# Kernel tail: the second expert contribution is summed on the TensorEngine in PSUM and the final LayerNorm is reordered

A Trainium2 kernel in raw Bass, reviewed for correctness before it was run.

## The reference

~~~python
import math
import jax, jax.numpy as jnp
from jax import lax
import numpy as np
D_MODEL = 1024
BATCH = 1
SEQ = 512
DEPTH = 1
DEC_BATCH = 8
DEC_SEQ = 4
PAST_LEN = 4096
PAGE_SIZE = 128
N_HEADS_M = 4
HEAD_DIM_M = 256
D_MLSTM = N_HEADS_M * HEAD_DIM_M
MLSTM_CHUNK = 64
POOL_WINDOWS = (2, 4, 8, 16)
N_POOL_GROUPS = 4
POOL_GROUP_DIM = 128
D_POOL = N_POOL_GROUPS * POOL_GROUP_DIM
POOL_BUF = 15
N_EXPERTS = 16
N_EXPERT_GROUPS = 4
EXPERTS_PER_GROUP = N_EXPERTS // N_EXPERT_GROUPS
TOP_K = 2
D_EXPERT = 512
N_IN = 4 * D_MLSTM + 2 * N_HEADS_M + D_POOL + 2 * D_MODEL
ALPHA = (2 * DEPTH) ** 0.25
BETA = (8 * DEPTH) ** -0.25
LN_EPS = 1e-5
kernel_name = "xlstm_pool_moe_hybrid_step"
def _layer_norm(x, g, b):
    xf = x.astype(jnp.float32)
    mu = jnp.mean(xf, -1, keepdims=True)
    var = jnp.mean(jnp.square(xf - mu), -1, keepdims=True)
    y = (xf - mu) * lax.rsqrt(var + LN_EPS) * g.astype(jnp.float32) + b.astype(jnp.float32)
    return y.astype(x.dtype)
def _mlstm_chunk(carry, inp):
    c_prev, n_prev, m_prev = carry
    q, k, v, li, lf = inp
    L = q.shape[2]
    b = jnp.cumsum(lf, axis=-1)
    causal = jnp.tril(jnp.ones((L, L), dtype=bool))
    d = jnp.where(causal, b[..., :, None] - b[..., None, :] + li[..., None, :], -jnp.inf)
    inter = b + m_prev[..., None]
    m_t = jnp.maximum(inter, jnp.max(d, -1))
    s_inter = jnp.exp(inter - m_t)
    qk = jnp.einsum('bhtd,bhsd->bhts', q, k) * jnp.exp(d - m_t[..., None])
    num = s_inter[..., None] * jnp.einsum('bhtd,bhde->bhte', q, c_prev) + jnp.einsum('bhts,bhse->bhte', qk, v)
    den = s_inter * jnp.einsum('bhtd,bhd->bht', q, n_prev) + jnp.sum(qk, -1)
    h = num / jnp.maximum(jnp.abs(den), jnp.exp(-m_t))[..., None]
    b_last = b[..., -1]
    d_last = b_last[..., None] - b + li
    inter_last = b_last + m_prev
    m_new = jnp.maximum(inter_last, jnp.max(d_last, -1))
    w_last = jnp.exp(d_last - m_new[..., None])
    s_last = jnp.exp(inter_last - m_new)
    c_new = s_last[..., None, None] * c_prev + jnp.einsum('bhs,bhsd,bhse->bhde', w_last, k, v)
    n_new = s_last[..., None] * n_prev + jnp.einsum('bhs,bhsd->bhd', w_last, k)
    return (c_new, n_new, m_new), h
def _to_chunks(a, n_chunks, chunk):
    a = jnp.moveaxis(a, 2, 1)
    a = a.reshape(a.shape[:2] + (n_chunks, chunk) + a.shape[3:])
    return jnp.moveaxis(a, 2, 0)
def _mlstm(q, k, v, li, lf, c0, n0, m0):
    B, T, H, _ = q.shape
    chunk = math.gcd(T, MLSTM_CHUNK)
    nc = T // chunk
    xs = (_to_chunks(q, nc, chunk), _to_chunks(k, nc, chunk), _to_chunks(v, nc, chunk),
          _to_chunks(li, nc, chunk), _to_chunks(lf, nc, chunk))
    (c1, n1, m1), h = lax.scan(_mlstm_chunk, (c0, n0, m0), xs)
    h = jnp.moveaxis(h, 0, 2).reshape(B, H, T, HEAD_DIM_M)
    return jnp.swapaxes(h, 1, 2), c1, n1, m1
def _causal_pool(u, buf, start):
    B, T, _ = u.shape
    ext = jnp.concatenate([buf.astype(jnp.float32), u.astype(jnp.float32)], axis=1)
    csum = jnp.concatenate([jnp.zeros((B, 1, D_POOL), jnp.float32), jnp.cumsum(ext, axis=1)], axis=1)
    uf = ext[:, POOL_BUF:]
    pos = start + jnp.arange(T)
    off = POOL_BUF + 1
    groups = []
    for g, w in enumerate(POOL_WINDOWS):
        sl = slice(g * POOL_GROUP_DIM, (g + 1) * POOL_GROUP_DIM)
        wsum = csum[:, off:off + T, sl] - csum[:, off - w:off - w + T, sl]
        cnt = jnp.minimum(pos + 1, w).astype(jnp.float32)
        groups.append(wsum / cnt[None, :, None] - uf[..., sl])
    return jnp.concatenate(groups, axis=-1), ext[:, -POOL_BUF:]
def _moe(x, w_router, b_router, w_e_gate, w_e_up, w_e_down):
    B, T, D = x.shape
    xt = x.reshape(B * T, D)
    probs = jax.nn.softmax((xt @ w_router).astype(jnp.float32) + b_router.astype(jnp.float32), axis=-1)
    gscore = jnp.sum(lax.top_k(probs.reshape(-1, N_EXPERT_GROUPS, EXPERTS_PER_GROUP), TOP_K)[0], -1)
    gsel = jnp.argmax(gscore, axis=-1)
    in_group = (jnp.arange(N_EXPERTS) // EXPERTS_PER_GROUP)[None, :] == gsel[:, None]
    vals, idx = lax.top_k(jnp.where(in_group, probs, -1.0), TOP_K)
    wts = vals / jnp.sum(vals, -1, keepdims=True)
    gate = jnp.sum(jax.nn.one_hot(idx, N_EXPERTS, dtype=jnp.float32) * wts[..., None], axis=1)
    h = jax.nn.silu(jnp.einsum('nd,edf->nef', xt, w_e_gate)) * jnp.einsum('nd,edf->nef', xt, w_e_up)
    h = h * gate[..., None].astype(h.dtype)
    return jnp.einsum('nef,efd->nd', h, w_e_down).reshape(B, T, D)
def _layer(x, c0, n0, m0, buf, start, w_in, b_gate, hn_gain, w_pool, pool_scale, w_proj_a, w_proj_b,
           w_out, ln1_g, ln1_b, ln2_g, ln2_b, w_router, b_router, w_e_gate, w_e_up, w_e_down):
    B, T, _ = x.shape
    f32 = jnp.float32
    z = x @ w_in
    cuts = [D_MLSTM, 2 * D_MLSTM, 3 * D_MLSTM, 4 * D_MLSTM, 4 * D_MLSTM + N_HEADS_M,
            4 * D_MLSTM + 2 * N_HEADS_M, 4 * D_MLSTM + 2 * N_HEADS_M + D_POOL,
            4 * D_MLSTM + 2 * N_HEADS_M + D_POOL + D_MODEL]
    q, k, v, o, gi, gf, u, ga, gb = jnp.split(z, cuts, axis=-1)
    q = q.astype(f32).reshape(B, T, N_HEADS_M, HEAD_DIM_M)
    k = k.astype(f32).reshape(B, T, N_HEADS_M, HEAD_DIM_M) * HEAD_DIM_M ** -0.5
    v = v.astype(f32).reshape(B, T, N_HEADS_M, HEAD_DIM_M)
    li = gi.astype(f32) + b_gate[:N_HEADS_M].astype(f32)
    lf = jax.nn.log_sigmoid(gf.astype(f32) + b_gate[N_HEADS_M:].astype(f32))
    h, c1, n1, m1 = _mlstm(q, k, v, li, lf, c0.astype(f32), n0.astype(f32), m0.astype(f32))
    mu = jnp.mean(h, -1, keepdims=True)
    var = jnp.mean(jnp.square(h - mu), -1, keepdims=True)
    h = (h - mu) * lax.rsqrt(var + LN_EPS) * hn_gain.astype(f32)
    y_a = (jax.nn.sigmoid(o) * h.reshape(B, T, D_MLSTM).astype(x.dtype)) @ w_proj_a
    pooled, buf_new = _causal_pool(u, buf, start)
    pooled = jnp.einsum('btgc,gce->btge', pooled.reshape(B, T, N_POOL_GROUPS, POOL_GROUP_DIM).astype(x.dtype), w_pool)
    y_b = (pooled.reshape(B, T, D_POOL) * pool_scale) @ w_proj_b
    mix = jax.nn.sigmoid(ga) * y_a + jax.nn.sigmoid(gb) * y_b
    x = _layer_norm(ALPHA * x + mix @ w_out, ln1_g, ln1_b)
    x = _layer_norm(ALPHA * x + _moe(x, w_router, b_router, w_e_gate, w_e_up, w_e_down), ln2_g, ln2_b)
    return x, c1, n1, m1, buf_new
def _trunk(x, c_all, n_all, m_all, buf_all, start, w_in, b_gate, hn_gain, w_pool, pool_scale, w_proj_a,
           w_proj_b, w_out, ln1_g, ln1_b, ln2_g, ln2_b, w_router, b_router, w_e_gate, w_e_up, w_e_down):
    cs, ns, ms, bs = [], [], [], []
    for l in range(DEPTH):
        x, c1, n1, m1, b1 = _layer(x, c_all[l], n_all[l], m_all[l], buf_all[l], start, w_in[l], b_gate[l],
                                   hn_gain[l], w_pool[l], pool_scale[l], w_proj_a[l], w_proj_b[l], w_out[l],
                                   ln1_g[l], ln1_b[l], ln2_g[l], ln2_b[l], w_router, b_router,
                                   w_e_gate[l], w_e_up[l], w_e_down[l])
        cs.append(c1)
        ns.append(n1)
        ms.append(m1)
        bs.append(b1)
    return x, jnp.stack(cs), jnp.stack(ns), jnp.stack(ms), jnp.stack(bs)
def setup_inputs(seed: int = 0) -> dict:
    key = jax.random.key(seed)
    ks = jax.random.split(key, 24)
    nrm = jax.random.normal
    H, dh = N_HEADS_M, HEAD_DIM_M
    forget_bias = jnp.linspace(3.0, 6.0, H)[None, :] + 0.1 * nrm(ks[7], (DEPTH, H))
    input_bias = 0.1 * nrm(ks[8], (DEPTH, H))
    return {
        "x_prompt": nrm(ks[0], (BATCH, SEQ, D_MODEL), jnp.float32),
        "x_sample": nrm(ks[1], (DEC_BATCH, DEC_SEQ, D_MODEL), jnp.float32),
        "state_C": nrm(ks[2], (DEPTH, DEC_BATCH, H, dh, dh), jnp.float32) * dh ** -0.5,
        "state_n": 0.5 * nrm(ks[3], (DEPTH, DEC_BATCH, H, dh), jnp.float32),
        "state_m": 0.5 * nrm(ks[4], (DEPTH, DEC_BATCH, H), jnp.float32),
        "state_pool": nrm(ks[5], (DEPTH, DEC_BATCH, POOL_BUF, D_POOL), jnp.float32),
        "w_in": nrm(ks[6], (DEPTH, D_MODEL, N_IN), jnp.float32) * D_MODEL ** -0.5,
        "b_gate": jnp.concatenate([input_bias, forget_bias], axis=-1).astype(jnp.float32),
        "hn_gain": 1.0 + 0.02 * nrm(ks[9], (DEPTH, H, dh), jnp.float32),
        "w_pool": nrm(ks[10], (DEPTH, N_POOL_GROUPS, POOL_GROUP_DIM, POOL_GROUP_DIM), jnp.float32) * POOL_GROUP_DIM ** -0.5,
        "pool_scale": 1.0 + 0.1 * nrm(ks[11], (DEPTH, D_POOL), jnp.float32),
        "w_proj_a": nrm(ks[12], (DEPTH, D_MLSTM, D_MODEL), jnp.float32) * D_MLSTM ** -0.5,
        "w_proj_b": nrm(ks[13], (DEPTH, D_POOL, D_MODEL), jnp.float32) * D_POOL ** -0.5,
        "w_out": nrm(ks[14], (DEPTH, D_MODEL, D_MODEL), jnp.float32) * (BETA * D_MODEL ** -0.5),
        "ln1_g": 1.0 + 0.02 * nrm(ks[15], (DEPTH, D_MODEL), jnp.float32),
        "ln1_b": 0.02 * nrm(ks[16], (DEPTH, D_MODEL), jnp.float32),
        "ln2_g": 1.0 + 0.02 * nrm(ks[17], (DEPTH, D_MODEL), jnp.float32),
        "ln2_b": 0.02 * nrm(ks[18], (DEPTH, D_MODEL), jnp.float32),
        "w_router": nrm(ks[19], (D_MODEL, N_EXPERTS), jnp.float32) * D_MODEL ** -0.5,
        "b_router": 0.01 * nrm(ks[20], (N_EXPERTS,), jnp.float32),
        "w_e_gate": nrm(ks[21], (DEPTH, N_EXPERTS, D_MODEL, D_EXPERT), jnp.float32) * D_MODEL ** -0.5,
        "w_e_up": nrm(ks[22], (DEPTH, N_EXPERTS, D_MODEL, D_EXPERT), jnp.float32) * D_MODEL ** -0.5,
        "w_e_down": nrm(ks[23], (DEPTH, N_EXPERTS, D_EXPERT, D_MODEL), jnp.float32) * (BETA * D_EXPERT ** -0.5),
    }
def reference(x_prompt, x_sample, state_C, state_n, state_m, state_pool, w_in, b_gate, hn_gain, w_pool,
              pool_scale, w_proj_a, w_proj_b, w_out, ln1_g, ln1_b, ln2_g, ln2_b, w_router, b_router,
              w_e_gate, w_e_up, w_e_down):
    f32 = jnp.float32
    bp = x_prompt.shape[0]
    c0 = jnp.zeros((DEPTH, bp, N_HEADS_M, HEAD_DIM_M, HEAD_DIM_M), f32)
    n0 = jnp.zeros((DEPTH, bp, N_HEADS_M, HEAD_DIM_M), f32)
    m0 = jnp.zeros((DEPTH, bp, N_HEADS_M), f32)
    buf0 = jnp.zeros((DEPTH, bp, POOL_BUF, D_POOL), f32)
    y_prompt, c_p, n_p, m_p, pool_p = _trunk(
        x_prompt, c0, n0, m0, buf0, 0, w_in, b_gate, hn_gain, w_pool, pool_scale, w_proj_a, w_proj_b,
        w_out, ln1_g, ln1_b, ln2_g, ln2_b, w_router, b_router, w_e_gate, w_e_up, w_e_down)
    y_sample, c_s, n_s, m_s, pool_s = _trunk(
        x_sample, state_C, state_n, state_m, state_pool, PAST_LEN, w_in, b_gate, hn_gain, w_pool, pool_scale,
        w_proj_a, w_proj_b, w_out, ln1_g, ln1_b, ln2_g, ln2_b, w_router, b_router, w_e_gate, w_e_up, w_e_down)
    return (y_prompt, y_sample,
            c_p.astype(state_C.dtype), n_p.astype(state_n.dtype), m_p.astype(state_m.dtype), pool_p.astype(state_pool.dtype),
            c_s.astype(state_C.dtype), n_s.astype(state_n.dtype), m_s.astype(state_m.dtype), pool_s.astype(state_pool.dtype))
_drawn_inputs = setup_inputs
def setup_inputs(seed=0):
    import zlib
    import numpy as np
    out = dict(_drawn_inputs(seed))
    spreads = {}
    factors = {}
    for name, (base, spread) in spreads.items():
        noise = np.random.default_rng([zlib.crc32(name.encode()), seed]).standard_normal(out[name].shape)
        drawn = base * np.exp(spread * noise) if base else spread * noise
        out[name] = __import__('jax').numpy.asarray(drawn.astype(out[name].dtype))
    for name, factor in factors.items():
        out[name] = (out[name] * factor).astype(out[name].dtype)
    return out
~~~

## The kernel before

This version passed the check below.

Parts that the change does not touch are left out, as marked.

~~~python
from contextlib import ExitStack
import concourse.bass as bass
from concourse import mybir
ALU = mybir.AluOpType
ACT = mybir.ActivationFunctionType
F32 = mybir.dt.float32
F32R = mybir.dt.float32r
BF16 = mybir.dt.bfloat16
I32 = mybir.dt.int32
U32 = mybir.dt.uint32
AX = mybir.AxisListType
P = 128
DM = 1024
SEQ, DB, DT = 512, 8, 4
NS = DB * DT
N = SEQ + NS
PT = SEQ // P
NT = PT + 1
HALF = N // 2
H, DH = 4, 256
NG, GD, BUF = 4, 128, 15
NE, EG, DE = 16, 4, 512
KT = DM // P
VW = DH + 2
ALPHA = 2.0 ** 0.25
EPS = 1e-5
FAR = -1e30
EXT = BUF + SEQ + DB * (BUF + DT)
XTRA = 8
ROWS = [P] * PT + [NS]
CONST = {}
# ... lines 32 to 39 left out
CW = _const_columns()
C_O, C_U, C_O3, C_GA0, C_PB, C_PA0, C_MIX, C_WO, C_MOE = 12, 15, 17, 18, 20, 22, 23, 32, 36
RAW_SLOTS, SPLIT_SLOTS, MOE_SLOTS, EXPERT_SLOTS = 3, 3, 6, 4
CHUNK = 2048
# ... lines 44 to 60 left out
Z = _wide_order()
J_WO = Z["WO", 0]
T_COL, T_SIL, T_N, T_HEAD, T_POOL, T_PREV, T_POUT, T_NOUT, T_LOGIT, T_POS = (
    0, 1, 2, 3, 51, 52, 53, 54, 55, 56)
T_PER_HEAD = 12
OH_FIRST = (0, 4, 10, NE)
H_PER_HEAD = 18
S_ROWS = NS // 4
class Steps:
# ... lines 70 to 77 left out
    def loop(self, turn, per):
        self.base, self.count, self.per, self.turn = self.base + self.count, 0, per, turn
    def end(self, turns):
        assert self.count == self.per, (self.count, self.per)
        self.base, self.count, self.per, self.turn = self.base + self.per * turns, 0, 0, 0
def build(nc, consts, x_prompt, x_sample, state_C, state_n, state_m, state_pool, w_in, b_gate, hn_gain, w_pool,
# ... lines 84 to 88 left out
    def sem(name):
        sems[name] = ctx.enter_context(nc.semaphore(name))
        return sems[name]
    x1_rows = nc.dram_tensor("x1_rows", [N, DM], F32).ap()
    y_slots = nc.dram_tensor("y_slots", [(NE + XTRA) * P, DM], F32).ap()
# ... lines 94 to 96 left out
    WIDTH = {F32: 4, F32R: 4, BF16: 2, I32: 4, U32: 4}
# ... lines 98 to 108 left out
    def region(nbytes):
        start = cursor[0]
        cursor[0] += nbytes
        return start
    def lay(start, end, *items):
        out = []
        for name, shape, dt in items:
# ... lines 116 to 119 left out
    cst = keep("cst", [P, CW])
    def const(name, rows=P):
        a, w = CONST[name]
        return cst[0:rows, a:a + w]
# ... lines 124 to 158 left out
    XW = KT * N + 96
# ... lines 160 to 165 left out
    XT_END, HT_END = r_xt + 2 * XW * 4, r1
# ... lines 167 to 188 left out
    pool_s = place("pool_s", [DB * BUF, NG * GD], F32, r_sg + 3 * N * 4)
    r_pool = r_moe
    r_mx = r_pool + 19584
    ext, pt = lay(r_pool, r_mx, ("ext", [P, NG, EXT], F32), ("pt", [P, NG, N], F32))
    sa, sbb = lay(r_mx, end, ("sa", [P, NG, EXT], F32), ("sbb", [P, NG - 1, EXT], F32))
    pbh = place("pbh", [P, NG, N], F32R, r_mx)
    pbl = place("pbl", [P, NG, N], F32R, r_mx + size([P, NG, EXT]))
    (po,) = lay(r_mx + size([P, NG, EXT]) + size([P, NG, N]), end, ("po", [P, NG, (DB + 1) * BUF], F32))
    (yb,) = lay(r_pool, r_mx, ("yb", [P, KT, N], F32))
    (mxl,) = lay(r_pool, r_mx, ("mxl", [P, XW], F32R))
    (mxh,) = lay(r_mx, end, ("mxh", [P, XW], F32R))
    (mxs,) = lay(r_pool + XW * 4, r_mx, ("mxs", [P, KT, NS], F32))
    x1, lng, lnb = lay(r_xt, XT_END, ("x1", [P, NT, DM], F32), ("lng", [P, DM], F32), ("lnb", [P, DM], F32))
    after_ln = r_xt + NT * DM * 4 + 2 * DM * 4
    hth, htl = lay(after_ln, XT_END, ("hth", [P, 4, P], F32R), ("htl", [P, 4, P], F32R))
    raw2 = place("raw2", [P, MOE_SLOTS, CHUNK], F32, r_ht)
    assert r_ht + MOE_SLOTS * CHUNK * 4 <= r_moe
    at_route = at_raw + 2 * CHUNK * 4
    x1t = [place(f"x1t{i}", [P, KT, P], F32, at_route + i * DM * 4) for i in range(2)]
    onehot, s1, selb = lay(at_route, at_route + CHUNK * 4, ("onehot", [P, NT, 6, P], BF16), ("s1", [P, NT, NE], F32),
                           ("selb", [P, NT, NE], BF16))
    rsm, rk, before_b, ones_b, gates_ab, dest_f, dx, cnt_v, ovf, incl, obase, zero16, idx_f, ovx, tok_bf, dest_i, idx_i, idx_c, ctl = lay(
        after_ln + 2 * size([P, 4, P]), XT_END, ("rsm", [P, 6, NT * EG], F32), ("rk", [P, NT, NE], F32),
        ("before_b", [P, P], BF16), ("ones_b", [P, P], BF16), ("gates_ab", [P, 2, NT], F32), ("dest_f", [P, 2, NT], F32),
        ("dx", [P, 2, NT], F32), ("cnt_v", [P, NE], F32), ("ovf", [P, NE], F32), ("incl", [P, NE], F32),
        ("obase", [P, NE], F32), ("zero16", [P, NE], F32), ("idx_f", [P, 2 * NE], F32), ("ovx", [P, XTRA, NE], F32),
        ("tok_bf", [P, NT * 2], BF16), ("dest_i", [P, 2, NT], I32), ("idx_i", [P, NE], I32), ("idx_c", [P, 1], I32),
        ("ctl", [P, XTRA + 1], I32))
    xg0, xg1, xgh0, xgh1, xgl0, xgl1, gs, hs, ys0, ys1, oh2 = lay(
        r_moe, end, ("xg0", [P, DM], F32), ("xg1", [P, DM], F32), ("xgh0", [P, KT, P], F32R),
        ("xgh1", [P, KT, P], F32R), ("xgl0", [P, KT, P], F32R), ("xgl1", [P, KT, P], F32R), ("gs", [P, DE], F32),
        ("hs", [P, DE], F32), ("ys0", [P, DM], F32), ("ys1", [P, DM], F32), ("oh2", [P, 2, NT, P], BF16))
    lg, pr, tmp_r, sel, gate, pos = lay(
        r_moe + 9 * DM * 4 + 2 * NT * P * 2, end,
        *[(n, [P, NT, NE], F32) for n in ("lg", "pr", "tmp_r", "sel", "gate", "pos")])
    dest = lg
    xg, xgh, xgl, ys = (xg0, xg1), (xgh0, xgh1), (xgl0, xgl1), (ys0, ys1)
    last_hi = place("last_hi", [P, CHUNK], F32R, at_raw)
    last_lo = place("last_lo", [P, CHUNK], F32R, at_raw + CHUNK * 4)
    def expert_slot(n):
        s = n % EXPERT_SLOTS
        return (split_hi[:, s, :], split_lo[:, s, :]) if s < SPLIT_SLOTS else (last_hi[:], last_lo[:])
    ya_rows = place("ya_rows", [P, PT, DM], F32, at_hi)
    ya_last = place("ya_last", [P, DM], F32, at_lo)
    ya = [ya_rows[:, i, :] for i in range(PT)] + [ya_last[:]]
    (ybk,) = lay(r_moe, end, ("ybk", [P, NT, DM], F32))
    yb_ = [ybk[:, i, :] for i in range(NT)]
    psum = ctx.enter_context(nc.psum_tensor("psum", [P, 8, 512], F32))
    def wide(j):
        return psum[:, 2 * (j % 2):2 * (j % 2) + 2, :]
    def narrow(j):
        return psum[:, 4 + j % 2, :]
    def halves(j):
        return wide(j)[:, :, 0:HALF]
    id_in, cst_in, par_in, gate_in, wg_in, nn_in, spn_in, wp_in, x1in, ln_in, wr_in = (
        sem(n) for n in (
            "id_in", "cst_in", "par_in", "gate_in", "wg_in", "nn_in", "spn_in", "wp_in", "x1in", "ln_in", "wr_in"))
    x_in = [sem(f"x_in{i}") for i in range(NT)]
    raw_in = [sem(f"raw_in{i}") for i in range(RAW_SLOTS)]
    raw2_in = [sem(f"raw2_in{i}") for i in range(MOE_SLOTS)]
    c_in, c_out, cp_out, outs, m_out, n_out, pool_out = (
        sem(n) for n in ("c_in", "c_out", "cp_out", "outs", "m_out", "n_out", "pool_out"))
    w_hi, w_lo = sem("w_hi"), sem("w_lo")
    z_done, t_done, h_done = sem("z_done"), sem("t_done"), sem("h_done")
    z_free = [sem("z_free0"), sem("z_free1")]
    t_free = [sem("t_free0"), sem("t_free1")]
    h_free = [sem(f"h_free{i}") for i in range(4)]
    x_hi_ok, wgh_ok, wgl_ok, wgz_ok = (sem(n) for n in ("x_hi_ok", "wgh_ok", "wgl_ok", "wgz_ok"))
    dve, act, pool = sem("dve_step"), sem("act_step"), sem("pool_step")
    gate_m, gate_l, row_ok, em_ok, rows_dve = (
        sem(n) for n in ("gate_m", "gate_l", "row_ok", "em_ok", "rows_dve"))
    ready = sem("ready")
    diag_ok, e_ok, n_ok, qm_ok, var_ok, rstd_ok, hn_ok, c_upd, cp_ok, = (
        sem(n) for n in ("diag_ok", "e_ok", "n_ok", "qm_ok", "var_ok", "rstd_ok", "hn_ok", "c_upd", "cp_ok",
                         ))
    pt_ok, po_ok, pbh_ok, hg_ok, gh_ok, gl_ok, = (
        sem(n) for n in ("pt_ok", "po_ok", "pbh_ok", "hg_ok", "gh_ok",
                         "gl_ok", ))
    mt2_ok, mix_ok, mxh_ok, mxl_ok = (
        sem(n) for n in ("mt2_ok", "mix_ok", "mxh_ok", "mxl_ok"))
    lv_ok, lr_ok, x1_out, x1_ok = (sem(n) for n in ("lv_ok", "lr_ok", "x1_out", "x1_ok"))
    sh_ok, se_ok, sel_ok, slot_ok, oh_ok, ix_done, idx_ok, xa_ok, bf_ok = (
        sem(n) for n in ("sh_ok", "se_ok", "sel_ok", "slot_ok", "oh_ok", "ix_done", "idx_ok", "xa_ok", "bf_ok"))
    xt_done, xgh_ok, xgl_ok, w_used, sig_ok, hs_ok, hi_done, hth_ok, htl_ok, ya_ok, yd_ok, y_out = (
        sem(n) for n in ("xt_done", "xgh_ok", "xgl_ok", "w_used", "sig_ok", "hs_ok", "hi_done", "hth_ok",
                         "htl_ok", "ya_ok", "yd_ok", "y_out"))
    g_in = [sem("g_in0"), sem("g_in1")]
    ys_out = [sem("ys_out0"), sem("ys_out1")]
    oh2_ok, ix2_done, ix2_ok, held_ok = (sem(n) for n in ("oh2_ok", "ix2_done", "ix2_ok", "held_ok"))
    y15_out, last_out = sem("y15_out"), sem("last_out")
    ya_in = [sem(f"ya_in{i}") for i in range(NT)]
    yb_in = [sem(f"yb_in{i}") for i in range(NT)]
    xal_ok, dve_tail = sem("xal_ok"), sem("dve_tail")
    fin_ok, v2_ok, r2_ok = (sem(n) for n in ("fin_ok", "v2_ok", "r2_ok"))
    def z_room(eng, j):
        if j >= 2:
            eng.wait_ge(z_free[j % 2], j // 2)
    def z_evacuated(eng, j):
        eng.wait_ge(z_free[j % 2], j // 2 + 1)
    def t_room(eng, j):
        if j >= 2:
            eng.wait_ge(t_free[j % 2], j // 2)
    def t_evacuated(eng, j):
        eng.wait_ge(t_free[j % 2], j // 2 + 1)
    def state_bank(n):
        return (6, 7, 4, 5)[n if n < 2 else (n - 2) % 4]
    def states_before(h, n):
        q = n if n < 2 else (n - 2) % 4
        return (5 * h + (0 if n < 2 else 1 + (n - 2) // 4)) if q < 2 else 4 * h + (n - 2) // 4
    def state_free(n):
        return h_free[n if n < 2 else (n - 2) % 4]
    def h_room(eng, h, n):
        if states_before(h, n):
            eng.wait_ge(state_free(n), states_before(h, n))
    def h_evac(eng, h, n):
        eng.wait_ge(state_free(n), states_before(h, n) + 1)
    def chunk_end(c):
        if c < C_O:
            return Z[(("Q", c // 3, 1), ("K", c // 3, 1), ("W", c // 3))[c % 3]]
        if c < C_U:
            return Z["O", 2 * (c - C_O) + 1]
# ... lines 310 to 335 left out
    def dense_split_lo(eng, c):
        eng.wait_ge(w_hi, c + 1)
        slot = c % SPLIT_SLOTS
        nc.vector.tensor_tensor(split_lo[:, slot, :], raw[:, c % RAW_SLOTS, :], split_hi[:, slot, :].bitcast(F32),
                                ALU.subtract).then_inc(w_lo, 1)
    def product3(out, a_hi, a_lo, b_hi, b_lo, first, last):
        nc.tensor.matmul(out, a_lo, b_hi, start=first, stop=False)
# ... lines 343 to 348 left out
    PB_AT = [0, 512, 896, 1152]
    block = ctx.enter_context(nc.Block())
    @block.sync
    def _(sp):
# ... lines 353 to 438 left out
        for i in range(PT):
            sp.dma_start(x1[:, i, :], x_prompt[0, i * P:(i + 1) * P, :]).then_inc(x1in, 16)
        sp.dma_start(x1[0:NS, PT, :], x_sample.rearrange("b t d -> (b t) d")).then_inc(x1in, 16)
        sp.dma_start(lng[:], ln1_g[0].partition_broadcast(P)).then_inc(ln_in, 16)
        sp.dma_start(lnb[:], ln1_b[0].partition_broadcast(P)).then_inc(ln_in, 16)
        def expert_chunk(slot, n_wait, wt, e, half):
# ... lines 445 to 459 left out
        def store_rows():
            for i in range(NT):
                sp.wait_ge(x1_ok, i + 1)
                r = ROWS[i]
                sp.dma_start(x1_rows[i * P:i * P + r, :], x1[0:r, i, :]).then_inc(x1_out, 16)
        store_rows()
        sp.wait_ge(x1_out, 16 * NT)
        sp.dma_start(lng[:], ln2_g[0].partition_broadcast(P)).then_inc(ln_in, 16)
        sp.dma_start(lnb[:], ln2_b[0].partition_broadcast(P)).then_inc(ln_in, 16)
        sp.wait_ge(g_in[0], 16)
# ... lines 470 to 492 left out
        for i in range(NT):
            r = ROWS[i]
            sp.wait_ge(fin_ok, i + 1)
            dst = y_prompt[0, i * P:(i + 1) * P, :] if i < PT else y_sample.rearrange("b t d -> (b t) d")
            sp.dma_start(dst, x1[0:r, i, :]).then_inc(outs, 16)
        sp.wait_ge(outs, 16 * NT)
        sp.wait_ge(pool_out, 32)
# ... lines 500 to 504 left out
    def _(pl):
# ... lines 506 to 520 left out
        for b in range(0, XTRA, 4):
            pl.dma_start(y_slots[(NE + b) * P:(NE + b + 4) * P, :].rearrange("(b p) d -> p b d", p=P),
                         x_hi[:, 0:4 * DM].bitcast(F32).rearrange("p (b d) -> p b d", b=4)).then_inc(y_out, 16)
        pl.dma_start(y_slots[(NE - 1) * P:NE * P, :], x_hi[:, 0:DM].bitcast(F32)).then_inc(y15_out, 16)
        for h in range(H):
            pl.wait_ge(var_ok, h + 1)
# ... lines 527 to 578 left out
        def gather_rows(a, buf, i):
            r = ROWS[i]
            idx = bass.IndirectOffsetOnAxis(ap=dest_i[0:r, a, i:i + 1].bitcast(U32), axis=0)
            pl.indirect_dma_start(buf[i][0:r], None, y_slots, idx).then_inc((ya_in, yb_in)[a][i], 16)
        pl.wait_ge(ys_out[0], 16 * NE // 2)
        pl.wait_ge(ys_out[1], 16 * (NE // 2 - 1))
# ... lines 585 to 596 left out
    def _(ac):
# ... lines 598 to 622 left out
        def key(h, c):
# ... lines 624 to 626 left out
            nc.scalar.activation(kt[:, c, N:].rearrange("p (g n) -> p g n", g=3),
                                 halves(j)[:, 1, SEQ - HALF:].unsqueeze(1).to_broadcast([P, 3, NS]), ACT.Copy,
                                 scale=DH ** -0.5).then_inc(z_free[j % 2], 1)
        def sample_values(h):
            j = Z["W", h]
# ... lines 632 to 638 left out
        ac.wait_ge(row_ok, 1)
        nc.scalar.activation(em[:], mt[:], ACT.Exp, scale=-1.0).then_inc(em_ok, 1)
        nc.scalar.activation(w_r[:], w_r[:], ACT.Exp).then_inc(em_ok, 1)
        nc.scalar.activation(sil[:], sil[:], ACT.Exp).then_inc(em_ok, 1)
# ... lines 643 to 675 left out
        def prompt_state(h):
            if h:
                ac.wait_ge(cp_out, 16 * h)
            for dt in range(2):
                ac.wait_ge(h_done, H_PER_HEAD * h + dt + 1)
                nc.scalar.copy(cp[:, dt, :], psum[:, state_bank(dt), 0:VW]).then_inc(state_free(dt), 1)
        def gate_sig(ct):
            j, s = Z["O", ct], o_gate[ct]
# ... lines 684 to 760 left out
        for g in range(NG):
            j = Z["P", g]
            ac.wait_ge(z_done, j + 1)
            nc.scalar.activation(two(pbh[:, g, :]), halves(j), ACT.Copy, scale=pscale[:, g:g + 1]).then_inc(pbh_ok, 1)
        for ct in range(KT):
            j = Z["PB", ct]
# ... lines 767 to 804 left out
        for i in range(NT):
            r = ROWS[i]
            nc.scalar.mul(x1[0:r, i, :], x1[0:r, i, :], ALPHA).then_inc(xal_ok, 1)
        def split_x(e):
            nc.scalar.copy(xgh[e % 2][:], wide(0).rearrange("p b (q t) -> p (b q) t", q=4)).then_inc(xgh_ok, 1)
        def split_h():
            nc.scalar.copy(hth[:], psum[:, 6, :].rearrange("p (q t) -> p q t", q=4)).then_inc(hth_ok, 1)
        def gate_sigmoid():
            nc.scalar.activation(gs[:], psum[:, 2, :], ACT.Sigmoid).then_inc(sig_ok, 1)
        def store_half(e):
            nc.scalar.copy(ys[e % 2][:, 0:512], psum[:, 4, :]).then_inc(ya_ok, 1)
        ac.wait_ge(xt_done, 1)
        split_x(0)
# ... lines 818 to 826 left out
        split_h()
        def turn(e, odd, last=False, y_used=None):
            n0 = 10 if odd else 16
            more = 16 * e - (16 if odd else 32)
# ... lines 831 to 844 left out
            ac.wait_ge(hi_done, e + 1)
            split_h()
        turn(1, True)
        turn(2, False)
        with ac.Fori(1, NE // 2 - 1) as t:
            turn(2 * t + 1, True, y_used=(ys_out[0], 16 * t))
            turn(2 * t + 2, False, y_used=(ys_out[1], 16 * t))
        turn(NE - 1, True, True, y_used=(ys_out[0], 16 * (NE // 2 - 1)))
        ac.wait_ge(w_used, 6 * NE)
        ac.wait_ge(ys_out[1], 16 * (NE // 2 - 1))
        store_half(1)
        extra = ac.value_load(ctl[0:1, XTRA:XTRA + 1], min_val=0, max_val=XTRA)
        with ac.If(extra > 0):
            with ac.Fori(0, XTRA) as j:
                ac.wait_ge(xt_done, j + (NE + 1))
                split_x(0)
                for m in range(6):
                    expert_hi(m, w_used, 6 * j + (96 if m < 4 else 93 + m), 16 * j + 256)
                    if m == 3:
                        ac.wait_ge(w_used, 6 * j + 98)
                        gate_sigmoid()
                ac.wait_ge(hi_done, j + (NE + 1))
                split_h()
                ac.wait_ge(w_used, 6 * j + 102)
                store_half(0)
            ac.nop()
        ac.nop()
    @block.vector
    def _(ve_):
        v = nc.vector
        st = Steps(dve)
        def step(ins):
            ve_.wait_ge(dve, st.mark(ins))
        def bc(ap, axis, shape):
            return ap.unsqueeze(axis).to_broadcast(shape)
        v.memset(x_hi[:, KT * N:].bitcast(F32), 0.0)
        v.memset(x_lo[:, KT * N:].bitcast(F32), 0.0)
        v.memset(col[:], 0.0)
        v.memset(hmv[:], 0.0)
        v.memset(mt[:, 0:SEQ], 0.0)
        for i in range(NT):
            r, j = ROWS[i], Z["X", i]
            ve_.wait_ge(x_hi_ok, i + 1)
            dst = lambda t: t[:, 0:KT * N].rearrange("p (k t) -> p k t", k=KT)[:, :, i * P:i * P + r]
            src = wide(j).rearrange("p b (q t) -> p (b q) t", q=4)[:, :, 0:r]
            v.tensor_tensor(dst(x_lo), src, dst(x_hi).bitcast(F32), ALU.subtract).then_inc(z_free[j % 2], 1)
        ve_.wait_ge(wgh_ok, 1)
        for q in range(2):
            last = v.tensor_tensor(wg_lo[:, :, 32 * q:32 * q + H], wg_raw[:, :, q * H:(q + 1) * H],
                                   wg_hi[:, :, 32 * q:32 * q + H].bitcast(F32), ALU.subtract)
        last.then_inc(wgl_ok, 1)
        v.memset(ve[:, :, DH:DH + 1], 1.0)
        v.memset(ve[:, :, DH + 1:VW], 0.0)
        v.memset(cb[:, :, :, DH + 1:VW], 0.0)
        dense_split_lo(ve_, 0)
# ... lines 900 to 910 left out
        ve_.wait_ge(gate_l, 1)
        step(v.scalar_tensor_tensor(lf[:], lf[:], 0.0, m_r[:], ALU.min, ALU.subtract))
        samp = lambda row: row[:, SEQ:N].rearrange("p (b t) -> p b t", b=DB)
        v.tensor_tensor_scan(bcum[:, 0:SEQ], lf[:, 0:SEQ], mt[:, 0:SEQ], 0.0, ALU.add, ALU.add)
        step(v.tensor_copy(samp(bcum)[:, :, 0:1], samp(lf)[:, :, 0:1]))
        for k in range(1, DT):
            step(v.tensor_tensor(samp(bcum)[:, :, k:k + 1], samp(bcum)[:, :, k - 1:k], samp(lf)[:, :, k:k + 1], ALU.add))
        step(v.tensor_tensor(g_r[:], li[:], bcum[:], ALU.subtract))
        v.tensor_tensor_scan(m_r[:, 0:SEQ], g_r[:, 0:SEQ], g_r[:, 0:SEQ], 0.0, ALU.max, ALU.max)
        mp = m_prev[:].unsqueeze(2)
# ... lines 921 to 930 left out
        v.tensor_tensor(sil[:, 0:NS].rearrange("p (b t) -> p b t", b=DB), mp.to_broadcast([H, DB, DT]), samp(m_r),
                        ALU.subtract)
        v.tensor_tensor(sil[:, NS:NS + DB].unsqueeze(2), mp, m_last, ALU.subtract).then_inc(row_ok, 1)
        dense_split_lo(ve_, 2)
        dense_split_lo(ve_, 3)
# ... lines 936 to 951 left out
        for h in range(H):
            v.tensor_tensor(smk[:, h], bc(sb40[:, h, 0:NS], 1, [P, DB, NS]),
                            const("seq_of").rearrange("p (b t) -> p b t", b=DB), ALU.mult).then_inc(ready, 1)
        ve_.wait_ge(par_in, 48)
        ve_.wait_ge(ready, H)
# ... lines 957 to 968 left out
        def gate_low(ct):
            ve_.wait_ge(gh_ok, ct + 1)
            v.tensor_tensor(gl[:, ct, :], o_gate[ct][:], gh[:, ct, :].bitcast(F32), ALU.subtract).then_inc(gl_ok, 1)
        def decay_start(h):
            c = ch[h % 2]
# ... lines 974 to 1034 left out
        def states(h, first, end_):
            for n in range(first, end_):
                b, c = 2 * ((n - 2) % 4) + (n - 2) // 8, (n - 2) // 4 % 2
                ve_.wait_ge(h_done, H_PER_HEAD * h + n + 1)
                v.scalar_tensor_tensor(cb[:, b, c, :], cb[:, b, c, :], ch[h % 2][:, 17 + b:18 + b],
                                       psum[:, state_bank(n), 0:VW], ALU.mult, ALU.add).then_inc(state_free(n), 1)
        def norm(h):
            ve_.wait_ge(rstd_ok, h + 1)
# ... lines 1043 to 1148 left out
        for g in range(NG):
            j = Z["P", g]
            ve_.wait_ge(pbh_ok, g + 1)
            v.scalar_tensor_tensor(two(pbl[:, g, :]), halves(j), pscale[:, g:g + 1], two(pbh[:, g, :]).bitcast(F32),
                                   ALU.mult, ALU.subtract).then_inc(z_free[j % 2], 1)
        dense_split_lo(ve_, C_MIX)
        dense_split_lo(ve_, C_MIX + 1)
# ... lines 1156 to 1158 left out
        def mix(t):
# ... lines 1160 to 1168 left out
            for c in range(2):
                ve_.wait_ge(mxh_ok, 2 * t + c + 1)
                at = slice((2 * t + c) * N, (2 * t + c + 1) * N)
                v.tensor_tensor(mxl[:, at], sg[c][:], mxh[:, at].bitcast(F32), ALU.subtract).then_inc(mxl_ok, 1)
        mix(0)
        dense_split_lo(ve_, C_MIX + 2)
# ... lines 1175 to 1180 left out
        def moe_split_lo(n, hi_count):
            ve_.wait_ge(w_hi, hi_count)
            hi, lo = expert_slot(n)
            v.tensor_tensor(lo, raw2[:, n % MOE_SLOTS, :], hi.bitcast(F32), ALU.subtract).then_inc(w_lo, 1)
        v.tensor_copy(before_b[:], const("before"))
        v.tensor_copy(ones_b[:], const("ones"))
# ... lines 1187 to 1193 left out
        def row_stats(i, var_sem):
# ... lines 1195 to 1198 left out
            step(v.bn_aggr(hmv[0:r, i, :], lst[0:r, i].rearrange("p q s -> p (q s)")))
            v.tensor_scalar(hve[0:r, i:i + 1], hmv[0:r, i, 1:2], EPS, None, ALU.add).then_inc(var_sem, 1)
        step(v.memset(lg[:], 0.0))
        ve_.wait_ge(ln_in, 32)
# ... lines 1203 to 1229 left out
        step(v.tensor_reduce(mx, lg[:], AX.X, ALU.max))
        v.tensor_tensor(lg[:], lg[:], bc(mx, 2, [P, NT, NE]), ALU.subtract).then_inc(sh_ok, 1)
        ve_.wait_ge(se_ok, 1)
        def rank(out, tmp, val, groups):
# ... lines 1234 to 1253 left out
        step(v.tensor_tensor(by4(sel), by4(sel), bc(gtm, 2, [P, NT * EG, 4]), ALU.mult))
        v.tensor_tensor(selb[:], sel[:], bc(const("valid"), 2, [P, NT, NE]), ALU.mult).then_inc(sel_ok, 1)
        ve_.wait_ge(sel_ok, 1)
        step(v.tensor_tensor(sel[:], sel[:], bc(const("valid"), 2, [P, NT, NE]), ALU.mult))
# ... lines 1258 to 1318 left out
        def x_low(e):
            v.tensor_tensor(xgl[e % 2][:], wide(0).rearrange("p b (q t) -> p (b q) t", q=4),
                            xgh[e % 2][:].bitcast(F32), ALU.subtract).then_inc(xgl_ok, 1)
        def silu(done):
            ve_.wait_ge(sig_ok, done + 1)
            ve_.wait_ge(dve, st.mark(v.tensor_tensor(gs[:], psum[:, 2, :], gs[:], ALU.mult)))
        def times_up():
            v.tensor_tensor(hs[:], psum[:, 3, :], gs[:], ALU.mult).then_inc(hs_ok, 1)
        def h_low():
            v.tensor_tensor(htl[:], psum[:, 6, :].rearrange("p (q t) -> p q t", q=4), hth[:].bitcast(F32),
                            ALU.subtract).then_inc(htl_ok, 1)
        def store_half(e):
            v.tensor_copy(ys[e % 2][:, 512:DM], psum[:, 5, :]).then_inc(yd_ok, 1)
        ve_.wait_ge(xgh_ok, 1)
        x_low(0)
# ... lines 1334 to 1344 left out
        slots_of(1)
        def turn(e, odd, last=False, y_used=None):
            n0 = 8 if odd else 14
            for j in range(6):
# ... lines 1349 to 1370 left out
        with ve_.Fori(1, NE // 2 - 1) as t:
            st.loop(t - 1, 2)
            turn(2 * t + 1, True, y_used=(ys_out[0], 16 * t))
            turn(2 * t + 2, False, y_used=(ys_out[1], 16 * t))
            st.end(NE // 2 - 2)
        turn(NE - 1, True, True, y_used=(ys_out[0], 16 * (NE // 2 - 1)))
        ve_.wait_ge(w_used, 6 * NE)
        ve_.wait_ge(ys_out[1], 16 * (NE // 2 - 1))
        store_half(1)
        extra = ve_.value_load(ctl[0:1, XTRA:XTRA + 1], min_val=0, max_val=XTRA)
        with ve_.If(extra > 0):
            with ve_.Fori(0, XTRA) as j:
                st.loop(j, 5)
                bx = rsx[:, 0:1]
                step(v.tensor_copy(bx, const("block")[:, bass.ds(j, 1)]))
                step(v.tensor_scalar(bx, bx, float(P), float(NE * P), ALU.mult, ALU.add))
                step(v.tensor_scalar(dx[:], dest_f[:], bx, None, ALU.subtract))
                for a in range(2):
                    last = v.tensor_tensor(oh2[:, a], bc(const("slot"), 1, [P, NT, P]), bc(dx[:, a, :], 2, [P, NT, P]),
                                           ALU.is_equal)
                last.then_inc(oh2_ok, 1)
                ve_.wait_ge(ix2_done, j + 1)
                step(v.tensor_copy(idx_f[:, 0:2], psum[:, 7, 0:2]))
                v.scalar_tensor_tensor(idx_c[:], idx_f[:, 1:2], float(P), idx_f[:, 0:1], ALU.mult, ALU.add
                                       ).then_inc(ix2_ok, 1)
                ve_.wait_ge(xgh_ok, j + (NE + 1))
                x_low(0)
                for m in range(6):
                    moe_split_lo(m, 6 * j + (C_MOE + 97 + m))
                    if m == 3:
                        silu(j + NE)
                        ve_.wait_ge(w_used, 6 * j + 100)
                        times_up()
                        ve_.wait_ge(hth_ok, j + (NE + 1))
                        h_low()
                ve_.wait_ge(w_used, 6 * j + 102)
                store_half(0)
                st.end(XTRA)
            ve_.nop()
        ve_.nop()
        tail = Steps(dve_tail)
        def step2(ins):
            ve_.wait_ge(dve_tail, tail.mark(ins))
        def combine(i, a):
            r = ROWS[i]
            ve_.wait_ge((ya_in, yb_in)[a][i], 16)
            return v.scalar_tensor_tensor(x1[0:r, i, :], (ya, yb_)[a][i][0:r], gates_ab[0:r, a, i:i + 1], x1[0:r, i, :],
                                          ALU.mult, ALU.add)
        for i in range(NT):
            ve_.wait_ge(xal_ok, i + 1)
            last = combine(i, 0)
        step2(last)
        ve_.wait_ge(ln_in, 64)
        def stats(i):
            r = ROWS[i]
            step2(combine(i, 1))
            for q in range(2):
                last = v.bn_stats(lst[0:r, i, q, :], x1[0:r, i, 512 * q:512 * q + 512])
            step2(last)
            step2(v.bn_aggr(hmv[0:r, i, :], lst[0:r, i].rearrange("p q s -> p (q s)")))
            v.tensor_scalar(hve[0:r, i:i + 1], hmv[0:r, i, 1:2], EPS, None, ALU.add).then_inc(v2_ok, 1)
        def normal(i):
            r = ROWS[i]
            step2(v.scalar_tensor_tensor(x1[0:r, i, :], x1[0:r, i, :], hmv[0:r, i, 0:1], lng[0:r, :], ALU.subtract,
                                         ALU.mult))
            ve_.wait_ge(r2_ok, i + 1)
            v.scalar_tensor_tensor(x1[0:r, i, :], x1[0:r, i, :], hrs[0:r, i:i + 1], lnb[0:r, :], ALU.mult, ALU.add
                                   ).then_inc(fin_ok, 1)
        for i in range(NT):
            stats(i)
            normal(i)
    @block.tensor
    def _(pe):
        mm = nc.tensor.matmul
        ident = const("ident")
        def chunk(c, k, a, n, kk=KT):
            slot, w = c % SPLIT_SLOTS, CHUNK // kk
            at = slice(k * w + a, k * w + a + n)
            if c == C_WO + 3:
                return last_hi[:, at], last_lo[:, at]
            return split_hi[:, slot, at], split_lo[:, slot, at]
        pe.wait_ge(id_in, 16)
        for i in range(NT):
            r, j = ROWS[i], Z["X", i]
            pe.wait_ge(x_in[i], 16)
            z_room(pe, j)
            out = wide(j).rearrange("p b (q t) -> p (b q) t", q=4)
            for k in range(KT):
                last = nc.tensor.transpose(out[:, k, 0:r], xn[0:r, i, whole(k)], ident[0:r, 0:r])
            last.then_inc(z_done, 1)
        z_evacuated(pe, Z["X", 3])
        z_evacuated(pe, Z["X", 4])
        pe.wait_ge(wgl_ok, 1)
        j = Z["G",]
        z_room(pe, j)
        for a in range(2):
            for k in range(KT):
# ... lines 1468 to 1660 left out
        pe.wait_ge(c_upd, H)
        nc.tensor.transpose(narrow(T_NOUT)[0:72, 0:P], ncols[:], ident).then_inc(t_done, 1)
        project(*gate_unit(7), x_hi, x_lo)
        for q in range(4):
# ... lines 1665 to 1748 left out
        for k in range(1, NT + 1):
            mm(out[:, k * NE:(NT + 1) * NE], ones_b[:], chosen[:, 0:(NT + 1 - k) * NE], start=k == 1, stop=False)
        mm(out[:, NE:NT * NE], before_b[:], chosen[:, NE:NT * NE], start=False, stop=True).then_inc(t_done, 1)
        def rows_of(g):
            pe.wait_ge(oh_ok, g + 1)
# ... lines 1754 to 1797 left out
        hidden_in()
        def turn(e, odd, n0, next_rows, first=False):
            pe.wait_ge(xgl_ok, e + 1)
            for j in range(4):
# ... lines 1802 to 1814 left out
            hidden_in()
        turn(1, True, 4, (g_in[0], 32), first=True)
        rows_of(1)
        turn(2, False, 10, (g_in[1], 32))
        rows_of(2)
        turn(3, True, 16, (g_in[0], 48))
        with pe.Fori(2, NE // 2 - 1) as t:
            turn(2 * t, False, 10, (g_in[1], 16 * t + 16))
            turn(2 * t + 1, True, 16, (g_in[0], 16 * t + 32))
        turn(NE - 2, False, 10, (g_in[1], 16 * (NE // 2)))
        turn(NE - 1, True, 16, None)
        pe.wait_ge(htl_ok, NE)
        pe.wait_ge(yd_ok, NE - 1)
        pe.wait_ge(ya_ok, NE - 1)
        for j in range(2):
            pe.wait_ge(w_lo, C_MOE + 95 + j)
            down(94 + j, j)
        extra = pe.value_load(ctl[0:1, XTRA:XTRA + 1], min_val=0, max_val=XTRA)
        with pe.If(extra > 0):
            with pe.Fori(0, XTRA) as j:
                pe.wait_ge(oh2_ok, j + 1)
                for a in range(2):
                    for i in range(NT):
                        last = mm(psum[:, 7, 0:2], oh2[:, a, i, :], tok_bf[:, 2 * i:2 * i + 2],
                                  start=a == 0 and i == 0, stop=a == 1 and i == NT - 1)
                last.then_inc(ix2_done, 1)
                pe.wait_ge(g_in[0], 16 * j + 16 * (NE // 2 + 1))
                rows_in(0)
                pe.wait_ge(xgl_ok, j + (NE + 1))
                for m in range(4):
                    pe.wait_ge(w_lo, 6 * j + (C_MOE + 97 + m))
                    up(0, m, 2 + m // 2, m % 2)
                pe.wait_ge(hs_ok, j + (NE + 1))
                hidden_in()
                pe.wait_ge(htl_ok, j + (NE + 1))
                pe.wait_ge(yd_ok, j + NE)
                pe.wait_ge(ya_ok, j + NE)
                for m in range(4, 6):
                    pe.wait_ge(w_lo, 6 * j + (C_MOE + 97 + m))
                    down(m, m - 4)
            pe.nop()
        pe.nop()
_INS = ["x_prompt", "x_sample", "state_C", "state_n", "state_m", "state_pool", "w_in", "b_gate", "hn_gain", "w_pool",
        "pool_scale", "w_proj_a", "w_proj_b", "w_out", "ln1_g", "ln1_b", "ln2_g", "ln2_b", "w_router", "b_router",
        "w_e_gate", "w_e_up", "w_e_down"]
_OUTS = [(1, SEQ, DM), (DB, DT, DM), (1, 1, H, DH, DH), (1, 1, H, DH), (1, 1, H), (1, 1, BUF, NG * GD),
         (1, DB, H, DH, DH), (1, DB, H, DH), (1, DB, H), (1, DB, BUF, NG * GD)]
def _constants():
    import numpy as np
    c = np.zeros((P, CW), np.float32)
    p, f = np.arange(P)[:, None], np.arange(P)[None, :]
    def put(name, value):
        a, w = CONST[name]
        c[:, a:a + w] = np.broadcast_to(value, (P, w))
    s = np.arange(NS)[None, :]
    put("ident", p == f)
    put("causal", np.where(p <= f, 0.0, FAR))
    put("causal_s", np.where((p // DT == s // DT) & (p <= s), 0.0, FAR))
    put("seq_of", (np.arange(DB)[:, None] == np.arange(NS)[None, :] // DT).reshape(1, -1))
    put("head_sel", (p == np.arange(H * P)[None, :] // P))
    put("tok_seq", (p // DT == np.arange(DB)[None, :]))
    put("first16", np.concatenate([1.0 / np.minimum(np.arange(16) + 1, 2 << g) for g in range(NG)])[None, :])
    put("before", p < f)
    put("ones", 1.0)
    put("slot", f)
    put("tokid", np.stack([np.broadcast_to(p, (P, NT)), np.broadcast_to(np.arange(NT)[None, :], (P, NT))],
                          2).reshape(P, -1))
    put("expert", np.arange(NE)[None, :])
    put("valid", np.arange(NT)[None, :] * P + p < N)
    put("block", np.arange(XTRA)[None, :])
    put("half", -0.5)
    return c
def kernel(**inputs):
# ... lines 1888 to 1890 left out
    from concourse.bass_utils import run_bass_kernel_spmd as _run
    nc = _bacc.Bacc("TRN2", target_bir_lowering=False, num_devices=1)
    arrays, args = {}, []
    for name, a in [("consts", _constants())] + [(n, _np.ascontiguousarray(inputs[n])) for n in _INS]:
        arrays[f"in_{name}_dram"] = a
        args.append(nc.dram_tensor(f"in_{name}_dram", a.shape, _mybir.dt.from_np(a.dtype), kind="ExternalInput").ap())
    for i, shape in enumerate(_OUTS):
        args.append(nc.dram_tensor(f"out_{i}_dram", shape, F32, kind="ExternalOutput").ap())
# ... lines 1899 to 1902 left out
~~~

## The change

The tail adds two gated expert rows to the scaled residual and then applies the second LayerNorm, with both additions on the VectorEngine. The change moves the second addition to the idle TensorEngine. An identity matmul places `x1` in PSUM while the second gather is still in flight, and a matmul with a diagonal of gates, built on the ScalarEngine, accumulates `yb` onto it. The VectorEngine then takes statistics straight from PSUM, and the next tile's statistics are placed between the centring and scaling of the current one to hide the wait for the reciprocal standard deviation.

~~~diff
--- before.py
+++ after.py
@@ -230,13 +230,15 @@
         return (split_hi[:, s, :], split_lo[:, s, :]) if s < SPLIT_SLOTS else (last_hi[:], last_lo[:])
     ya_rows = place("ya_rows", [P, PT, DM], F32, at_hi)
     ya_last = place("ya_last", [P, DM], F32, at_lo)
     ya = [ya_rows[:, i, :] for i in range(PT)] + [ya_last[:]]
-    (ybk,) = lay(r_moe, end, ("ybk", [P, NT, DM], F32))
+    ybk, diag = lay(r_moe, end, ("ybk", [P, NT, DM], F32), ("diag", [P, NT, P], F32))
     yb_ = [ybk[:, i, :] for i in range(NT)]
     psum = ctx.enter_context(nc.psum_tensor("psum", [P, 8, 512], F32))
     def wide(j):
         return psum[:, 2 * (j % 2):2 * (j % 2) + 2, :]
+    def summed(i):
+        return psum[:, 2 * (i % PT):2 * (i % PT) + 2, :]
     def narrow(j):
         return psum[:, 4 + j % 2, :]
     def halves(j):
         return wide(j)[:, :, 0:HALF]
@@ -278,8 +280,9 @@
     y15_out, last_out = sem("y15_out"), sem("last_out")
     ya_in = [sem(f"ya_in{i}") for i in range(NT)]
     yb_in = [sem(f"yb_in{i}") for i in range(NT)]
     xal_ok, dve_tail = sem("xal_ok"), sem("dve_tail")
+    dg_ok, xa2_ok, pc_ok, pf_ok = (sem(n) for n in ("dg_ok", "xa2_ok", "pc_ok", "pf_ok"))
     fin_ok, v2_ok, r2_ok = (sem(n) for n in ("fin_ok", "v2_ok", "r2_ok"))
     def z_room(eng, j):
         if j >= 2:
             eng.wait_ge(z_free[j % 2], j // 2)
@@ -868,8 +871,12 @@
                 ac.wait_ge(w_used, 6 * j + 102)
                 store_half(0)
             ac.nop()
         ac.nop()
+        for i in range(NT):
+            r = ROWS[i]
+            nc.scalar.activation(diag[0:r, i, 0:r], const("ident", r)[:, 0:r], ACT.Copy, scale=gates_ab[0:r, 1, i:i + 1]
+                                 ).then_inc(dg_ok, 1)
     @block.vector
     def _(ve_):
         v = nc.vector
         st = Steps(dve)
@@ -1410,35 +1417,38 @@
         ve_.nop()
         tail = Steps(dve_tail)
         def step2(ins):
             ve_.wait_ge(dve_tail, tail.mark(ins))
-        def combine(i, a):
+        for i in range(NT):
             r = ROWS[i]
-            ve_.wait_ge((ya_in, yb_in)[a][i], 16)
-            return v.scalar_tensor_tensor(x1[0:r, i, :], (ya, yb_)[a][i][0:r], gates_ab[0:r, a, i:i + 1], x1[0:r, i, :],
-                                          ALU.mult, ALU.add)
-        for i in range(NT):
             ve_.wait_ge(xal_ok, i + 1)
-            last = combine(i, 0)
-        step2(last)
+            ve_.wait_ge(ya_in[i], 16)
+            v.scalar_tensor_tensor(x1[0:r, i, :], ya[i][0:r], gates_ab[0:r, 0, i:i + 1], x1[0:r, i, :], ALU.mult, ALU.add
+                                   ).then_inc(xa2_ok, 1)
         ve_.wait_ge(ln_in, 64)
         def stats(i):
             r = ROWS[i]
-            step2(combine(i, 1))
+            ve_.wait_ge(pc_ok, i + 1)
             for q in range(2):
-                last = v.bn_stats(lst[0:r, i, q, :], x1[0:r, i, 512 * q:512 * q + 512])
+                last = v.bn_stats(lst[0:r, i, q, :], summed(i)[0:r, q, :])
             step2(last)
             step2(v.bn_aggr(hmv[0:r, i, :], lst[0:r, i].rearrange("p q s -> p (q s)")))
             v.tensor_scalar(hve[0:r, i:i + 1], hmv[0:r, i, 1:2], EPS, None, ALU.add).then_inc(v2_ok, 1)
+        def centred(i):
+            r = ROWS[i]
+            v.scalar_tensor_tensor(x1[0:r, i, :], summed(i)[0:r].rearrange("p b n -> p (b n)"), hmv[0:r, i, 0:1],
+                                   lng[0:r, :], ALU.subtract, ALU.mult).then_inc(pf_ok, 1)
         def normal(i):
             r = ROWS[i]
-            step2(v.scalar_tensor_tensor(x1[0:r, i, :], x1[0:r, i, :], hmv[0:r, i, 0:1], lng[0:r, :], ALU.subtract,
-                                         ALU.mult))
+            ve_.wait_ge(pf_ok, i + 1)
             ve_.wait_ge(r2_ok, i + 1)
             v.scalar_tensor_tensor(x1[0:r, i, :], x1[0:r, i, :], hrs[0:r, i:i + 1], lnb[0:r, :], ALU.mult, ALU.add
                                    ).then_inc(fin_ok, 1)
+        stats(0)
         for i in range(NT):
-            stats(i)
+            centred(i)
+            if i < NT - 1:
+                stats(i + 1)
             normal(i)
     @block.tensor
     def _(pe):
         mm = nc.tensor.matmul
@@ -1853,8 +1863,29 @@
                     pe.wait_ge(w_lo, 6 * j + (C_MOE + 97 + m))
                     down(m, m - 4)
             pe.nop()
         pe.nop()
+        def sum_start(i):
+            r = ROWS[i]
+            pe.wait_ge(xa2_ok, i + 1)
+            if i >= PT:
+                pe.wait_ge(pf_ok, i - PT + 1)
+            for q in range(2):
+                mm(summed(i)[0:r, q, :], ident[0:r, 0:r], x1[0:r, i, q * 512:q * 512 + 512], start=True, stop=False)
+        def sum_end(i):
+            r = ROWS[i]
+            pe.wait_ge(dg_ok, i + 1)
+            pe.wait_ge(yb_in[i], 16)
+            for q in range(2):
+                last = mm(summed(i)[0:r, q, :], diag[0:r, i, 0:r], yb_[i][0:r, q * 512:q * 512 + 512], start=False,
+                          stop=True)
+            last.then_inc(pc_ok, 1)
+        for i in range(PT):
+            sum_start(i)
+        for i in range(PT):
+            sum_end(i)
+        sum_start(PT)
+        sum_end(PT)
 _INS = ["x_prompt", "x_sample", "state_C", "state_n", "state_m", "state_pool", "w_in", "b_gate", "hn_gain", "w_pool",
         "pool_scale", "w_proj_a", "w_proj_b", "w_out", "ln1_g", "ln1_b", "ln2_g", "ln2_b", "w_router", "b_router",
         "w_e_gate", "w_e_up", "w_e_down"]
 _OUTS = [(1, SEQ, DM), (DB, DT, DM), (1, 1, H, DH, DH), (1, 1, H, DH), (1, 1, H), (1, 1, BUF, NG * GD),
~~~

## The check

The check is the build for the chip, then a run in the instruction-level simulator with its race detector on. The run must end, and the outputs must be finite and agree with the reference within bounds. The ways it can end:

A. it passes
B. a data race: two accesses to the same memory (SBUF, PSUM or DRAM) that nothing orders, a PSUM bank conflict among them
C. a semaphore race: a wait that different increments can meet, or an increment or clear that is not ordered with a wait and can change what the wait sees
D. deadlock or hang: instructions wait on each other for ever, whether the build finds the cycle, the simulator stops, or the run times out
E. NaN or inf turns up in an output or on the way
F. wrong values: finite, but they differ from the reference by more than the check allows
G. a read of memory that was never written or still holds another tile's data, or an access out of bounds
H. the build refuses the kernel: no space, an operand or instruction that the hardware rules do not allow, or a check of the builder such as low-precision accumulation
I. the chip stops the program with an error

## The review, before the run

**PSUM reuse on entry to the tail (highest risk).** `summed(i)` is banks `2*(i % PT)` and the next one. The four opening calls of `sum_start` therefore write all eight banks before any `sum_end`. Each bank's last reader in the expert phase has to be ordered before that write.

- Banks 0 and 1: read by `split_x` on ACT and `x_low` on DVE. `x_low` follows `xgh_ok`, and PE waits on `xgl_ok`. Safe.
- Banks 2 and 3: the sigmoid leads to `sig_ok`, then silu and `times_up` to `hs_ok`, which PE waits on. Safe.
- Bank 6: `split_h`, then `h_low`, then `pe.wait_ge(htl_ok, NE)`. Safe.
- Bank 7: the visible reads are on DVE, earlier in program order than the increments of `xa2_ok`. Safe as far as shown.
- Bank 5: DVE's `store_half(1)` precedes the `xa2_ok` instructions on the same engine. Safe.
- Bank 4: ACT's final `store_half(1)` runs `nc.scalar.copy(ys[e % 2][:, 0:512], psum[:, 4, :]).then_inc(ya_ok, 1)`, which raises `ya_ok` to 16. PE's last wait on this semaphore is `pe.wait_ge(ya_ok, NE - 1)`, which is 15 and covers expert 14 only.

`sum_start(2)` writes bank 4 after `pe.wait_ge(xa2_ok, 3)` alone. DVE raises `xa2_ok` after `xal_ok` and `ya_in[i]`. ACT raises `xal_ok` before the first `split_x(0)`, so it says nothing about the last copy. `ya_in` would help only if the first gather waited for expert 15's store.

The layout says it does not. `ya_rows` holds four tiles, 16384 bytes, over split_hi slots 0 and 1, and `ya_last` goes to split_lo slot 0. That leaves slot 2, chunk 94, for the last down product. Expert 15's rows are also filled from `x_hi` under `y15_out`, and the visible gather waits stop at `16 * (NE // 2 - 1)` on `ys_out[1]`, which is expert 13. The first gather is evidently meant to run before expert 15 is stored.

`dg_ok` follows the ACT copy in program order, but PE first waits on it in `sum_end(0)`, after `sum_start(2)`. The overflow loop shows the protection needed: `pe.wait_ge(ya_ok, j + NE)` before it reuses bank 4. The tail has no such wait. ACT's read and PE's write of bank 4 look unordered, even though three 1024-wide DVE operations make real overlap unlikely. The Trainium skill's PSUM page asks for guarding by bank and quadrant, and timing luck is not a guard. The omitted gather lines are the only possible rescue.

**Later PSUM reuse.** Tile 4 returns to banks 0 and 1 behind `pf_ok >= 1`, which follows `stats(0)` and `centred(0)` on DVE. `pc_ok` counts 1 to 5, once per tile, against `stats(i)`. Safe.

**Accumulation.** Each bank holds one group, opened with `start=True` and closed with `start=False, stop=True`. No other matmul falls between in that bank, so the written-bits stay valid. Each output is 512 fp32, exactly one bank.

**SBUF reuse.** `ybk` takes 20480 bytes and `diag` the next 2560, over `xgl1`. ACT writes `diag` after `w_used >= 96`, so PE's last read of `xgl1` is done. The overflow loop uses the index-0 buffers. `x1` is overwritten by `centred(i)` only after `pc_ok`, so after PE has read it.

**Semaphores and progress.** `xa2_ok`, `dg_ok`, `pc_ok` and `pf_ok` each have one incrementing engine. `stats(4)` needs `sum_end(4)`, which needs `pf_ok >= 1`, already raised by `centred(0)`. There is no cycle.

**Same-engine hazards.** `bn_stats` and `bn_aggr` are followed by `step2`. `normal` waits on `pf_ok` and `r2_ok`. Safe.

**Numerics and operand rules.** `diag` is symmetric, so its transpose gives gate times row. Operands are fp32. `centred` has one PSUM input. The 32-row last tile is sliced consistently, and every element of `diag` that is read has been written.

The place deserving the least trust is `sum_start(2)` against ACT's last bank-4 read.

A 17%, B 74%, C 2%, D 2%, E 1%, F 1%, G 1%, H 2%, I 0%

Forecast: B

## The result

The version failed with a data race.

~~~text
PsumBankConflict: PSUM bank conflict (core 0): PE WRITE(psum) and the earlier Activation READ(psum) both use PSUM bank 4, partitions 0-31, and nothing orders them: the earlier instruction is Activation instruction #395 and engine PE is only synchronized with Activation instructions through #394. Two engines may not access one 2048-byte PSUM bank within the same 32-partition quadrant at the same time, reads included and whether or not their bytes overlap (here partitions 0-127 on Activation and 0-127 on PE): the bank is one single-ported RAM per partition and the hardware does not arbitrate. On trn2 the NEFF runs to completion and NRT reports TRAINIUM_NC_ERROR_TYPE_PSUM_COLLISION (NRT_EXEC_COMPLETED_WITH_ERR, code 1004), a colliding read can return corrupted data and a colliding Activation or DVE write is mostly dropped; measured for every pairing of a PE write, an Activation read or write and a DVE read or write in one block, clean across quadrants and across banks. Order the two with a semaphore wait, or put them on different banks. (neuron-cc's scheduler fences such pairs, in a pass concourse does not run; Tile serializes the accesses to each PSUM bank.)
Prior Instruction I-1436 : ACT TensorCopy wait:S[ys_out1]>=112 out=[dt.float32@ys1_172_set:[[1024, 128], [1, 512]]] in=[dt.float32@psum_set+2048:[[4096, 128], [1, 512]]]  update:S[ya_ok]++1
Current Instruction I-8671 :  PE Matmult wait:S[xa2_ok]>=3 out=[dt.float32@psum_set+2048:[[4096, 128], [1, 512]]] in=[dt.float32@x1_133_set+2048:[[5120, 128], [1, 512]], dt.float32@cst_49_set:[[1556, 128], [1, 128]]] start_tensor_calc=True stop_tensor_calc=False tile_size=(128, 128) tile_position=(0, 0) 
~~~

## The repair

A later version passed the same check. Against the failing version:

~~~diff
--- before.py
+++ after.py
@@ -1873,18 +1873,19 @@
                 mm(summed(i)[0:r, q, :], ident[0:r, 0:r], x1[0:r, i, q * 512:q * 512 + 512], start=True, stop=False)
         def sum_end(i):
             r = ROWS[i]
             pe.wait_ge(dg_ok, i + 1)
             pe.wait_ge(yb_in[i], 16)
             for q in range(2):
                 last = mm(summed(i)[0:r, q, :], diag[0:r, i, 0:r], yb_[i][0:r, q * 512:q * 512 + 512], start=False,
                           stop=True)
             last.then_inc(pc_ok, 1)
+        pe.wait_ge(dg_ok, 1)
         for i in range(PT):
             sum_start(i)
         for i in range(PT):
             sum_end(i)
         sum_start(PT)
         sum_end(PT)
 _INS = ["x_prompt", "x_sample", "state_C", "state_n", "state_m", "state_pool", "w_in", "b_gate", "hn_gain", "w_pool",
         "pool_scale", "w_proj_a", "w_proj_b", "w_out", "ln1_g", "ln1_b", "ln2_g", "ln2_b", "w_router", "b_router",
         "w_e_gate", "w_e_up", "w_e_down"]
~~~

## Why

The fault is a missing order between ACT's last PSUM evacuation and the first tail matmul that reuses the same bank.

**The two instructions.** The earlier one is ACT's copy out of bank 4. The tool prints its wait as `S[ys_out1]>=112`, its output as `ys1` and its update as `S[ya_ok]++1`. That is the `store_half(1)` after `ac.wait_ge(ys_out[1], 16 * (NE // 2 - 1))`, since 16 * 7 = 112. It reads `psum[:, 4, :]`.

The later one is a PE matmul with `wait:S[xa2_ok]>=3`. That wait is `pe.wait_ge(xa2_ok, i + 1)` with i = 2. Its input starts at `x1` + 2048 elements, which is tile 2, and its output is `psum` + 2048 elements, which is 4 * 512, the start of bank 4. It is the q = 0 matmul of `sum_start(2)`, because `summed(2)` is banks 4 and 5.

**Why nothing orders them.**
- Each expert's ACT store raises `ya_ok` by one. PE's last wait on it outside the overflow loop is `pe.wait_ge(ya_ok, NE - 1)`, which is 15. The copy in question raises it to 16.
- `xa2_ok` is raised by DVE. Before that, DVE waits on `xal_ok`, which ACT raised before the expert phase, and on `ya_in[i]`, raised by the gathers.
- `dg_ok` comes after the copy in ACT's program order. PE first waits on it in `sum_end(0)`, after all four opening `sum_start` calls.

So PE's knowledge of ACT stops one instruction short, which is what the message says: through #394, with the copy at #395. The run also shows that the gather lines left out of the listing add no order through `ya_in`.

The old tail did its additions and statistics on DVE in SBUF, and PE wrote no PSUM after the expert phase. The final ACT store therefore had no later PE writer to protect against. The change created that writer.

**The overflow branch.** The copy named is the one ahead of the loop. Had PE entered the loop, `pe.wait_ge(ya_ok, j + NE)` at j = 0 would have covered it, so this run evidently skipped the loop. If the loop ran, its last trip has PE waiting for `ya_ok` >= 7 + 16 = 23, while ACT's final `store_half(0)` raises it to 24. By the lines shown nothing else covers that last store, but the gather and store lines left out could, so whether the same hole is there on that path is not settled (not run).

**The repair.** It is one line, `pe.wait_ge(dg_ok, 1)`, ahead of the first `sum_start`. Only ACT raises `dg_ok`, and its first `diag` activation, which brings it to 1, follows `store_half(1)` and the overflow block in ACT's code. ACT's queue is strictly first in, first out, so by then the bank 4 read is finished, on either path. This is a real ordering and so a cure.

It adds no cycle in the lines shown: the `diag` activations wait for nothing in PE's tail. ACT's copy waits for `w_used` at 6 * NE, which PE's earlier down products raise.

The line can also delay `sum_start(0)` and `sum_start(1)`, which use banks 0 to 3 and do not need it. The `dg_ok` wait in `sum_end(0)` becomes redundant and stays. All other lines in the diff are context.

A plain `pe.wait_ge(ya_ok, NE)` would cover the path that ran, but would not by itself cover the last store of the overflow loop (not run).

The evidence does not settle whether the two accesses overlapped in time; the checker reports missing order.

## On a chip

It can do harm: the Trainium skill's PSUM page reports that an ACT read colliding with a PE write in one bank and quadrant raises `PSUM_COLLISION`, ends with status 1004 and mostly returns wrong data, here in the last expert's stored rows. Whether it strikes depends on the real timing, and no hardware run is shown; three DVE combines must finish before PE reaches bank 4, so it may seldom or never happen.

## The review in hindsight

The review named the fault exactly: `sum_start(2)` against ACT's last bank 4 read, with letter B. The deciding step was to list all eight banks on entry to the tail and ask for each one's last reader and what PE had waited for since. That turned up `ya_ok` at 15 against a final count of 16. It then closed the indirect routes one by one: `xal_ok` is too early, `dg_ok` is waited on too late, and `ya_in` probably does not depend on expert 15's store.

It rightly marked the last of these as resting on lines left out; the run confirmed that they add no order.

One small gap remains. The review holds up `pe.wait_ge(ya_ok, j + NE)` in the overflow loop as "the protection needed". It did not note that this wait is also one short after the loop's last trip, 23 against 24. A tail wait copied from it with the value `NE` would not by itself cover that last store, whereas a wait on `dg_ok` covers both paths.

## What to carry to other kernels

When a change gives an engine new PSUM writes at the end of a kernel, list every bank's last reader from the phase before and find the wait that covers that very read, not the one before it. A producer's waits commonly trail by one iteration, so the final evacuation may have had no waiter on the producer's engine when the new write appeared. One place to look for the missing order is an increment that comes later in the reader's own program order, after any branch. Check that the engine runs its queue in order, that the increment is carried by an engine instruction and not by a trailing nop, that no other increment can bring the semaphore to that count, and that the wait stands before the first reuse of the bank.
